# A change to a kernel

A Trainium2 kernel in Tile. Each change is traced through the code before it is run; then its result is given, and at the end why.

## The inputs

From the reference program:

~~~python
D_MODEL = 1024
BATCH = 1
SEQ = 2048
DEPTH = 1
CHUNK = 64
N_META = 16
D_MIX = D_MODEL
HEAD_DIM = 64
LRU_WIDTH = D_MIX // 4
LRU_HEADS = LRU_WIDTH // HEAD_DIM
CONV_A = 4
LRU_C = 8.0
FOX_WIDTH = D_MIX // 2
FOX_HEADS = FOX_WIDTH // HEAD_DIM
Q_BLOCK = 128
RWKV_WIDTH = D_MIX - LRU_WIDTH - FOX_WIDTH
RWKV_HEADS = RWKV_WIDTH // HEAD_DIM
W_RANK = 64
A_RANK = 64
G_RANK = 128
V_RANK = 32
GN_EPS = 64e-5
A_COLS = 2 * LRU_WIDTH
B_COLS = 3 * FOX_WIDTH + FOX_HEADS
C_COLS = 3 * RWKV_WIDTH + W_RANK + A_RANK + G_RANK
D_IN = A_COLS + B_COLS + C_COLS
C_SPLITS = (RWKV_WIDTH, 2 * RWKV_WIDTH, 3 * RWKV_WIDTH, 3 * RWKV_WIDTH + W_RANK, 3 * RWKV_WIDTH + W_RANK + A_RANK)
D_FF = 2816
CONV_F = 3
EPS = 1e-6
kernel_name = "hybrid_lru_fox_rwkv7_stream_block"
~~~

The reference program's inputs, by name, type and shape:

~~~text
x: float32 [1, 2048, 1024]
meta_tokens: float32 [16, 1024]
norm_mix_pre: float32 [1, 1024]
norm_mix_post: float32 [1, 1024]
norm_ffn_pre: float32 [1, 1024]
norm_ffn_post: float32 [1, 1024]
w_in: float32 [1, 1024, 3080]
w_out: float32 [1, 1024, 1024]
lru_conv_w: float32 [1, 4, 256]
lru_conv_b: float32 [1, 256]
lru_gate_a_w: float32 [1, 4, 64, 64]
lru_gate_a_b: float32 [1, 256]
lru_gate_x_w: float32 [1, 4, 64, 64]
lru_gate_x_b: float32 [1, 256]
lru_lambda: float32 [1, 256]
fox_f_bias: float32 [1, 8]
rwkv_mu: float32 [1, 1024]
rwkv_w0: float32 [1, 256]
rwkv_w_up: float32 [1, 64, 256]
rwkv_a0: float32 [1, 256]
rwkv_a_up: float32 [1, 64, 256]
rwkv_g_up: float32 [1, 128, 256]
rwkv_v0: float32 [0, 256]
rwkv_v_down: float32 [0, 256, 32]
rwkv_v_up: float32 [0, 32, 256]
rwkv_k_k: float32 [1, 256]
rwkv_k_a: float32 [1, 256]
rwkv_r_k: float32 [1, 4, 64]
rwkv_ln_w: float32 [1, 256]
rwkv_ln_b: float32 [1, 256]
ffn_up: float32 [1, 1024, 5632]
ffn_conv: float32 [1, 3, 5632]
ffn_down: float32 [1, 2816, 1024]
~~~

## The kernel

This version passes the check below. Parts that the changes do not touch are left out, as marked.

~~~python
from contextlib import ExitStack, nullcontext
import concourse.bass as bass
import concourse.tile as tile
from concourse import mybir
from concourse.masks import make_identity
from concourse._compat import with_exitstack
F32 = mybir.dt.float32
F32R = mybir.dt.float32r
BF16 = mybir.dt.bfloat16
I32 = mybir.dt.int32
AF = mybir.ActivationFunctionType
ALU = mybir.AluOpType
AX = mybir.AxisListType
PSUM = bass.MemoryType.PSUM
DRAM = bass.MemoryType.DRAM
P = 128
D = 1024
KD = D // P
META = 16
SEQ = 2048
# ... lines 21 to 26 left out
NFF = FF // P
# ... lines 28 to 31 left out
        self.ctx = ctx
# ... lines 33 to 39 left out
    def n(self, s):
        self.uid += 1
        return f"{s}_{self.uid}"
# ... lines 43 to 57 left out
    for _ in range(3):
# ... lines 59 to 61 left out
def rstd_from(nc, v, ss, width, apart=False):
    stt = nc.vector.scalar_tensor_tensor
    ms, hx, y, t = (v[:, i : i + 1] for i in range(4))
# ... lines 65 to 67 left out
    for _ in range(3):
# ... lines 69 to 72 left out
        stt(t, y, hx, y, op0=ALU.mult, op1=ALU.mult)
# ... lines 74 to 79 left out
    nc.scalar.activation(y, sums[0], AF.Sqrt, scale=1.0 / width, bias=ms)
    nc.vector.reciprocal(y, y)
    return y
def rstd_of(core, v, src, width, junk):
    ss = v[:, 4:5]
    if core.root:
        half = width // 2
        sums = ss, v[:, 5:6]
# ... lines 88 to 91 left out
    core.nc.scalar.activation(junk, src, AF.Square, accum_out=ss)
    return rstd_from(core.nc, v, ss, width, core.apart)
def norm_transpose(core, pools, psum, src, rows, gain, pieces):
# ... lines 95 to 97 left out
    junk = pools["st"].tile([P, D], BF16, tag="stv", name=core.n("xj"), bufs=1)
# ... lines 99 to 102 left out
def transpose_split(core, psum, xt, rows, pieces):
    nc = core.nc
    for k0 in range(0, KD, 4):
# ... lines 106 to 110 left out
        ks = slice(k0, k0 + 4)
# ... lines 112 to 120 left out
def load_parts(core, raws, src, hi, lo):
    pool, tag, bufs = raws
    raw = pool.tile(list(hi.shape), F32, tag=tag, name=core.n("raw"), bufs=bufs)
    core.loaded = core.nc.sync.dma_start(raw[:], src)
    core.nc.scalar.activation(hi, raw[:], AF.Copy)
    core.nc.vector.tensor_tensor(lo, raw[:], hi, op=ALU.subtract)
def mm3(nc, out, ah, al, bh, bl, first, last, more=False):
# ... lines 128 to 131 left out
    tiles = [(0, META)] + [(META + P * i, P) for i in range(SEQ // P)]
    cuts = ((0, 4, 7), (7, 10, 13), (13, 15, 17))[part]
    return [tiles[a:e] for a, e in zip(cuts, cuts[1:])]
def w_in_norm(core, pools, psum, x, meta, gain, part):
    blocks = []
    for b, tl in enumerate(w_in_tokens(part)):
        t0 = tl[0][0]
# ... lines 139 to 142 left out
    for t0, n, tl, hi, lo in blocks:
        for s, rows in tl:
            src = meta if s < META else x[s - META : s - META + rows, :]
# ... lines 146 to 149 left out
def w_in_weights(core, pools, w_in, c0, scr, part):
    if part == 0:
        src = w_in[:, c0 : c0 + P].rearrange("(k p) c -> p k c", p=P)
        pair = split_load(core, pools["w"], (pools["nt"], "nt_x", None), src, [P, KD, P], "w")
    else:
        pair = [pools["w"].tile([P, KD, P], F32R, tag=s, name=core.n(s)) for s in ("wh", "wl")]
    for t, kept in zip(pair, w_in_kept(scr, c0)):
        t = t[:].rearrange("p k c -> p (k c)").bitcast(F32)
        core.loaded = core.nc.sync.dma_start(*((kept, t) if part == 0 else (t, kept)))
    return pair
def w_in_step(core, pools, psum, weights, block, kind, c0, scr):
# ... lines 161 to 163 left out
    t0, n, tl, hi, lo = block
# ... lines 165 to 183 left out
    def turn():
        r0 = c0 - 1536
        pt = psum.tile([P, 4, P], F32, tag="mm", name=core.n("psv"))
        for i, (s, rows) in enumerate(tl):
# ... lines 188 to 216 left out
    for t0, n, tl, hi, lo in blocks:
# ... lines 218 to 227 left out
def w_in_part(core, pools, psum, w_in, blocks, scr, part):
# ... lines 229 to 231 left out
    waiting = [None]
    def step(*args):
        after = w_in_step(core, pools, psum, *args, scr)
        if waiting[0]:
            waiting[0]()
        waiting[0] = after
# ... lines 238 to 242 left out
    last = [(w_in_weights(core, pools, w_in, c0, scr, part), kind, c0) for kind, c0 in units[-2:]]
# ... lines 244 to 247 left out
def scratch(tc, ctx, core):
    dr = ctx.enter_context(tc.tile_pool(name="scr", bufs=1, space=DRAM))
    scr = {
# ... lines 251 to 260 left out
        "part": dr.tile([SEQ, D], F32, name="scr_part"),
# ... lines 262 to 267 left out
        scr[s] = dr.tile([512, T], F32, name="scr_" + s)
# ... lines 269 to 277 left out
    core.future = c.tile([META, META], F32, name="future")
    core.futureb, core.identb = (c.tile([P, P], BF16, name=s) for s in ("futureb", "identb"))
# ... lines 280 to 285 left out
    core.ones_row = c.tile([1, P], F32, name="ones_row")
    nc.vector.memset(core.ones_row[:], 1.0)
    core.ccol = c.tile([P, NKT, NH], F32, name="ccol")
    nc.vector.memset(core.ccol[:], 0.0)
    core.cref = c.tile([P, NKT, NH], F32, name="cref")
    core.ncref = c.tile([1, NKT, NH], F32, name="ncref")
    core.ctail = c.tile([NH, META], F32, name="ctail")
    nc.vector.memset(core.ctail[:], 0.0)
    core.ones_col = c.tile([P, 1], F32R, name="ones_col")
    nc.vector.memset(core.ones_col[:].bitcast(F32), 1.0)
    core.ones_64 = c.tile([META, 64], F32, name="ones_64")
    nc.vector.memset(core.ones_64[:], 1.0)
    core.ones_8 = c.tile([NH, 1], F32, name="ones_8")
    nc.vector.memset(core.ones_8[:], 1.0)
def gate_block(core, R, f_bias, scr, tl):
    nc = core.nc
    t0, n = tl[0][0], sum(r for _, r in tl)
    if t0 == 0:
        core.fb = core.const.tile([NH, 1], F32, name="fb")
# ... lines 305 to 347 left out
class Attn:
    ONES = 1
    def __init__(self, core, pool, psum, more, scr):
        self.core, self.pool, self.psum, self.more, self.scr = core, pool, psum, more, scr
# ... lines 352 to 354 left out
        self.pending, self.loads, self.steps, self.beside = None, [], [], iter(())
# ... lines 356 to 391 left out
    def keys(self, h, nt):
        nc, scr = self.nc, self.scr
        n = META + P * (nt - 1)
        r = slice(64 * h, 64 * h + 64)
        if n <= KHALF:
            i, half = divmod(self.place, 2)
# ... lines 398 to 415 left out
    def maxima(self, h, b, keys):
        nc, core, scr = self.nc, self.core, self.scr
        k1, k2, v1 = keys
        r = slice(64 * h, 64 * h + 64)
        t0, n, ref = META + 512 * b, 512, 4 * b
# ... lines 421 to 432 left out
        for i, (qo, rows, prior) in enumerate(qt):
            for ci in range(len(MAX_CUTS) - 1):
# ... lines 435 to 437 left out
                ps, last = self.mx(), e == prior + rows
# ... lines 439 to 465 left out
        nc, core, scr = self.nc, self.core, self.scr
        tt = nc.vector.tensor_tensor
# ... lines 468 to 474 left out
        for t, r0, src in ((k2, 0, "kh"), (q3, 0, "qh"), (k1, 0, "kh"), (k1, 64, "kl"), (q1, 0, "qh"), (q1, 64, "qh"), (q2, 0, "ql")):
# ... lines 476 to 526 left out
    def weights(self, h, b, keys, queries, fill):
        nc, core, scr = self.nc, self.core, self.scr
        k1, k2, v1 = keys
        q1, q2, bias = queries
        t0, n = META + 512 * b, 512
# ... lines 532 to 537 left out
        sums, done = {}, 0
        def group_scores(group):
            nonlocal done
            out = []
            for jj in range(0, len(group), 2):
# ... lines 543 to 546 left out
                for j, rows, c0, mw, mo in group[jj : jj + 2]:
                    w, ks = n - c0, P * j
# ... lines 549 to 554 left out
                    last = nc.scalar.activation(p[:rows, :w], ps[:rows, :w], AF.Exp, bias=bias[:rows, j : j + 1])
                    if mw:
                        last = nc.gpsimd.affine_select(
# ... lines 558 to 562 left out
        def group_values(group, ps_, start, end):
            if start:
                sums["po"] = self.psum.tile([P, 512], F32, tag="pv", name=core.n("po"), bufs=1)
                sums["acc"] = self.t([P, 512], "acc")
            po, acc = sums["po"], sums["acc"]
            for i, ((p, _), (j, rows, c0, mw, mo)) in enumerate(zip(ps_, group)):
                at = 64 * (i % 2)
# ... lines 570 to 594 left out
        def ending(po, acc):
# ... lines 596 to 605 left out
            rb = []
# ... lines 607 to 653 left out
        for half, bs in enumerate(((0, 1), (2, 3))):
# ... lines 655 to 671 left out
        for _ in self.beside:
            pass
        for _, _, f in self.later:
            f()
def columns(core, pool, psum, vecs, name, out=None):
# ... lines 677 to 680 left out
    at = 0
    rows = pool.tile([P, P], F32, tag="colrows", name=core.n("rows"))
    todo = list(vecs)
    done = 0
    while todo:
# ... lines 686 to 691 left out
        if at == P or not todo:
# ... lines 693 to 696 left out
            at = 0
# ... lines 698 to 703 left out
CH = 64
# ... lines 705 to 782 left out
class Rwkv:
# ... lines 784 to 789 left out
        self.core, self.pool, self.dpool, self.psum, self.epsum = core, pool, dpool, psum, epsum
        self.scr, self.k = scr, k
# ... lines 792 to 796 left out
        return self.psum.tile([P, 512], F32, tag="at", name=self.core.n("rps"), bufs=2)
# ... lines 798 to 811 left out
    def block(self, b):
# ... lines 813 to 817 left out
        tt = nc.vector.tensor_tensor
        stt = nc.vector.scalar_tensor_tensor
        flat = lambda t: t.rearrange("p c t -> p (c t)")
        half = lambda t, p: t[:, p * nch : (p + 1) * nch]
# ... lines 822 to 833 left out
        for rows, s, out in ((slice(0, 64), "w0_h", sig), (slice(64, 128), "a0_h", av)):
# ... lines 835 to 854 left out
        tt(sig, cs, sig, op=ALU.subtract)
# ... lines 856 to 889 left out
    def chunks(self, b, nch, sg, rav, bk, wc, bon):
        nc, k, core = self.nc, self.k, self.core
        tt = nc.vector.tensor_tensor
# ... lines 893 to 914 left out
        parts = 2 if nblk == 64 else 1
# ... lines 916 to 936 left out
        np_ = nblk * parts
        ix = self.t([P, 256], "ix")
        x3 = ix[:np_, : 16 * jw].rearrange("p (j s) -> p j s", s=16)
        nc.vector.tensor_copy(ix[:np_, : 16 * jw], k["unit"][parts][:np_, :])
        nc.vector.memset(ia[:np_, 0:256:17], 1.0)
        a3 = ia[:np_].rearrange("p (s t) -> p t s", t=16)
        tmp = self.t([P, 256], "itmp")
        for t in range(1, 16):
            m3 = tmp[:np_, : jw * (t + 1)].rearrange("p (j s) -> p j s", s=t + 1)
            nc.gpsimd.tensor_tensor(m3, x3[:, :, : t + 1], a3[:, t : t + 1, : t + 1].to_broadcast([np_, jw, t + 1]), op=ALU.mult)
            nc.vector.tensor_reduce(x3[:, :, t : t + 1], m3, axis=AX.X, op=ALU.add)
        dxv = dx[:ni].rearrange("i q (u j) s -> u (i q) (j s)", u=parts)
        for q in range(parts):
# ... lines 950 to 1034 left out
        gain = self.ps().rearrange("p (c a t) -> p c a t", a=2, t=64)
        for c in range(nch):
            for h in range(2):
                for p in range(2):
                    j = 2 * (p * nch + c) + h
                    nc.tensor.matmul(
                        gain[64 * h : 64 * h + 64, c, p], sc[:, j, 0:64], w3[:, j, 0:64],
                        start=c == 0 and p == 0, stop=False, skip_group_check=True,
                    )
        for c in range(nch):
            for h in range(2):
                hs = slice(64 * h, 64 * h + 64)
                for p in range(2):
                    nc.tensor.matmul(
                        gain[hs, c, p], gt[hs, p * nch + c], st[hs, c, p], start=False, stop=True,
                        skip_group_check=True,
                    )
            nc.vector.tensor_copy(st[:, c + 1], gain[:, c])
# ... lines 1053 to 1055 left out
        R_ = min(P, CH * nch)
# ... lines 1057 to 1060 left out
        on = og[:R_, 0:4].rearrange("p j t -> p (j t)")[:, : 256 * ntl].rearrange("p (q a t) -> p q a t", a=2, t=P)
        fo = og[:, 8:12].rearrange("p j t -> p (j t)")[:, : 2 * CH * nch].rearrange("p (a t) -> p a t", a=2)
        sm = self.t([P, 4, ntl * 2, 2], "gsm")
        mean, ss, r1, t0 = (sm[:R_, i] for i in range(4))
        v4 = lambda t: t.rearrange("p q a h t -> p (q a) h t")
        for h in range(2):
# ... lines 1067 to 1088 left out
            tt(v4(od)[:, :, h], pv, mh.to_broadcast([R_, 2 * ntl, 64]), op=ALU.subtract)
# ... lines 1090 to 1092 left out
        rsqrt(nc, r1, ss, t0)
# ... lines 1094 to 1098 left out
        for p in range(2):
# ... lines 1100 to 1108 left out
            nc.scalar.activation(
                fo[:, p], ps[:, :n], AF.Identity,
                scale=k["ln_w"][:, p : p + 1], bias=k["ln_b"][:, p : p + 1],
            )
            tt(fo[:, p], fo[:, p], bon[:, p * nch : (p + 1) * nch].rearrange("p c t -> p (c t)"), op=ALU.add)
            tt(fo[:, p], fo[:, p], pg[:, :n], op=ALU.mult)
        t0 = self.start(b) + a
        nc.sync.dma_start(
            self.scr["mix"][768:1024, t0 : t0 + n - a].rearrange("(p r) t -> r p t", r=P), fo[:, :, a:n]
        )
        yield
def lru_consts(core, pool, psum, w):
# ... lines 1121 to 1137 left out
    e, s, s2, acc, t, pos = (v[:, i] for i in range(6))
# ... lines 1139 to 1143 left out
    nc.vector.tensor_tensor(s2, s, s, op=ALU.mult)
    nc.vector.memset(acc, 1.0 / 17)
    for d in (15, 13, 11, 9, 7, 5, 3, 1):
        nc.vector.tensor_tensor(acc, acc, s2, op=ALU.mult)
# ... lines 1148 to 1159 left out
def lru_block(core, R, scr, k, b):
    nc = core.nc
    t0 = max(0, Rwkv.start(b))
    n = min(T, Rwkv.start(b + 1)) - t0
    c0 = PAD + t0
    tt = nc.vector.tensor_tensor
# ... lines 1166 to 1168 left out
    def raw(row, a):
        t = R.t([P, 260], "lraw", bufs=2)[:, : c0 + n - a]
        nc.sync.dma_start(t, scr["p"][row : row + P, a : c0 + n])
        return t
    for p in range(2):
# ... lines 1174 to 1193 left out
        tt(u, al, al, op=ALU.mult)
# ... lines 1195 to 1203 left out
        tt(y, y, ya, op=ALU.mult)
# ... lines 1205 to 1207 left out
        nc.sync.dma_start(scr["mix"][P * p : P * p + P, t0 : t0 + n], u)
        yield
class Banks:
    def __init__(self, core, pools):
        self.core, self.pools, self.wide, self.turn = core, pools, False, -1
    def next(self):
        if not self.wide:
            pool, tag, n = self.pools[-2]
        else:
            self.turn += 1
            ring = [p for p in self.pools for _ in range(p[2])]
            pool, tag, n = ring[self.turn % len(ring)]
        return pool.tile([P, 512], F32, tag=tag, name=self.core.n("pswo"), bufs=n)
def w_out_split(core, pool, w_out, scr):
    for k in range(KD):
        hi, lo = (pool.tile([P, D], F32R, tag="nt_x", name=core.n("wo")) for _ in range(2))
        load_parts(core, (pool, "nt_x", None), w_out[k * P : (k + 1) * P, :], hi[:], lo[:])
        for i, t in enumerate((hi, lo)):
            core.nc.sync.dma_start(scr["wo"][k, i], t[:].bitcast(F32))
        yield
def w_out_load(core, pool, scr):
    nc = core.nc
    wh = pool.tile([P, KD, D], F32R, tag="woh", name="woh", bufs=1)
    wl = pool.tile([P, KD, D], F32R, tag="wol", name="wol", bufs=1)
    for k in range(KD):
        for i, t in enumerate((wh, wl)):
            nc.sync.dma_start(t[:, k].bitcast(F32), scr["wo"][k, i])
    return wh, wl
def w_out_tile(core, pool, psum, scr, w, x, meta, gain, s, rows, v):
# ... lines 1237 to 1241 left out
    load_parts(core, (pool, "wr", 1), mixed, mh[:, :, :rows], ml[:, :, :rows])
    xt = pool.tile([P, D], F32, tag="wx", name=core.n("wx"))
    nc.sync.dma_start(xt[:rows], meta[s : s + rows, :] if s < META else x[s - META : s - META + rows, :])
    halves = []
    for c in range(2):
# ... lines 1247 to 1250 left out
        halves.append(ps)
    junk = [mh[:, 4 * c : 4 * c + 4].rearrange("p k t -> p (k t)") for c in range(2)]
    add_normed(core, pool, halves, rows, gain, xt, junk)
    nc.sync.dma_start(scr["h"][s : s + rows, :], xt[:rows])
    return xt, rstd_of(core, v[:rows], xt[:rows], D, mh[:rows].rearrange("p k t -> p (k t)"))
def add_normed(core, pool, halves, rows, gain, x, junk):
    nc = core.nc
    v = pool.tile([P, 8], F32, tag="rs2", name=core.n("rs2"))
    s0, s1 = v[:rows, 4:5], v[:rows, 5:6]
    for c, acc in ((0, s0), (1, s1)):
        nc.scalar.activation(junk[c][:rows], halves[c][:rows], AF.Square, accum_out=acc)
    if core.root:
        r1 = rstd_root(core, v[:rows], (s0, s1), D)
    else:
        nc.vector.tensor_tensor(s0, s0, s1, op=ALU.add)
        r1 = rstd_from(nc, v[:rows], s0, D, core.apart)
    for c in range(2):
        cs = slice(512 * c, 512 * c + 512)
        y = halves[c][:rows]
        nc.vector.scalar_tensor_tensor(y, y, r1, gain[:rows, cs], op0=ALU.mult, op1=ALU.mult)
        nc.vector.tensor_tensor(x[:rows, cs], x[:rows, cs], y, op=ALU.add)
def add_scaled(core, pool, halves, gain, x, junk):
    nc = core.nc
    v = pool.tile([P, 8], F32, tag="rs2", name=core.n("rs2"))
    sums = v[:, 4:5], v[:, 5:6]
    for y, acc in zip(halves, sums):
        nc.scalar.activation(junk, y, AF.Square, accum_out=acc)
    for c, y in enumerate(halves):
        nc.vector.tensor_tensor(y, y, gain[:, 512 * c : 512 * c + 512], op=ALU.mult)
    r1 = rstd_root(core, v, sums, D)
    for c, y in enumerate(halves):
        xc = x[:, 512 * c : 512 * c + 512]
        nc.vector.scalar_tensor_tensor(xc, y, r1, xc, op0=ALU.mult, op1=ALU.add)
HALO = 2
FFN_TILES = [(0, HALO)] + [(HALO + P * i, P) for i in range(SEQ // P)]
FBLK = 342
# ... lines 1287 to 1289 left out
PRODUCTS = {
    "p1": ("g0", "a0", "x"), "p5": ("s1", "t1", "y"), "p6": ("s2", "t2", "x"), "p3": ("s4", "b1", "y"),
    "p7": ("s3", "t3", "x"), "p2": ("g1", "a1", "z"), "p4": ("v1", "t4", "x"),
}
OPERANDS = list(PRODUCTS.values())
def ffn_norm(core, pool, psum, scr, s, rows, rs, gain, quarters, sup):
    nc = core.nc
    xt = pool.tile([P, D], F32, tag="nt_x", name=core.n("xt"))
    t0 = s + META - HALO
    nc.sync.dma_start(xt[:rows], scr["h"][t0 : t0 + rows, :])
    nc.vector.scalar_tensor_tensor(xt[:rows], xt[:rows], rs[:rows], gain[:rows], op0=ALU.mult, op1=ALU.mult)
    for half in range(2):
        ps = psum.tile([P, 4, P], F32, tag="mm", name=core.n("pst"))
        for k in range(HK):
            k0 = P * (HK * half + k)
            nc.tensor.transpose(ps[:, k, :rows], xt[:rows, k0 : k0 + P], core.ident[:rows, :rows])
        for i, blk in enumerate("ab"):
            b0 = FBLK * (2 * sup + i)
            a, e = max(s, b0), min(s + rows, b0 + FN)
            if a < e:
                core.evac(quarters[f"{blk}{half}"][:, :, a - b0 : e - b0], ps[:, :, a - s : e - s])
QUARTERS = ("a0", "a1", "b0", "b1", "t1", "t2", "t4")
def ffn_quarters(core, pool, sup):
    t = pool.tile([P, len(QUARTERS), HK, FN], F32, tag="q", name=core.n("q"))
    q = {s: t[:, i] for i, s in enumerate(QUARTERS)}
    used = SEQ + HALO - FBLK * (2 * sup + 1)
    if used < FN:
        for s in ("b0", "b1"):
            core.nc.gpsimd.memset(q[s][:, :, used:], 0.0)
    return q
def ffn_sums(core, q, after=nullcontext):
    q["t3"] = q["b0"]
    for k in range(HK):
        for o, x, y in (("t1", "b0", "a0"), ("t2", "b1", "t1"), ("t3", "b1", "b0"), ("t4", "a1", "t2")):
            with after():
                core.nc.gpsimd.tensor_tensor(q[o][:, k], q[x][:, k], q[y][:, k], op=ALU.subtract)
            yield
def split(core, hi, lo, src, eng=None):
    core.nc.scalar.activation(hi, src, AF.Copy)
    (eng or core.nc.vector).tensor_tensor(lo, src, hi, op=ALU.subtract)
def ffn_operand(core, pools, q, i):
    core.slot = (getattr(core, "slot", -1) + 1) % len(pools)
    t = pools[core.slot].tile([P, 2, HK, FN], F32R, tag="xo", name=core.n("xo"))
    split(core, t[:, 0], t[:, 1], q[OPERANDS[i][1]])
    return t
SUMS = ("s2", "s4", "s3", "s1")
def up_sums(core, pool, w_up, scr, js):
    nc = core.nc
    tt = nc.gpsimd.tensor_tensor
    n = HK // 2
    for j, z in ((j, n * i) for j in js for i in range(2)):
# ... lines 1341 to 1345 left out
        tt(v1, v0, v1, op=ALU.add)
        for o, x, y in ((v0, g0, v0), (g0, v1, g0), (g1, g1, g0)):
            tt(o, x, y, op=ALU.subtract)
# ... lines 1349 to 1351 left out
def down_sums(core, raws, w_down, scr, after):
    nc = core.nc
    for k in range(DOWN_PAIRS):
        l0, r0, l1, r1 = q = [raws.tile([P, 512], F32, tag="uq", name=core.n("ds")) for _ in range(4)]
        for i, t in enumerate(q):
            at = P * (2 * k + i // 2)
            nc.sync.dma_start(t[:], w_down[at : at + P, 512 * (i % 2) : 512 * (i % 2) + 512])
        for i, (o, x, y) in enumerate(((l0, r0, l0), (r0, r1, r0), (r1, r1, l0), (l1, l1, r1))):
            with after():
                nc.gpsimd.tensor_tensor(o[:], x[:], y[:], op=ALU.subtract)
            yield
        for i, t in enumerate(q):
            nc.sync.dma_start(scr["ds"][k, :, 512 * i : 512 * i + 512], t[:])
SUM_OF = {"s1": ("v0", "v1", ALU.add), "s2": ("s1", "g0", ALU.subtract), "s4": ("g1", "s2", ALU.subtract),
          "s3": ("g0", "v0", ALU.subtract)}
class UpWeights:
    def __init__(self, core, raws, ring, w_up, scr, j, sup):
        self.core, self.raws, self.ring, self.w_up, self.scr, self.j = core, raws, ring, w_up, scr, j
        self.own = sup == 0 and j not in EARLY
        self.raw = {s: self.load(s) for s in ("g0", "v0", "v1", "g1")} if self.own else {}
    def new(self):
        return self.raws.tile([P, HK, P], F32, tag="uq", name=self.core.n("uq"))
    def load(self, s):
        raw, j = self.new(), self.j
        if s in SUMS:
            src = self.kept(s)
        else:
            r0, c0 = 512 * int(s[1]), FF * (s[0] == "v") + P * j
            src = self.w_up[r0 : r0 + 512, c0 : c0 + P].rearrange("(k p) c -> p k c", p=P)
        self.core.nc.sync.dma_start(raw[:], src)
# ... lines 1382 to 1385 left out
    def operand(self, i):
        core, s = self.core, OPERANDS[i][0]
        if not self.own:
            raw = self.load(s)
        elif s in SUMS:
            x, y, op = SUM_OF[s]
            raw = self.raw[s] = self.raw["v0"] if s == "s3" else self.new()
            core.nc.gpsimd.tensor_tensor(raw[:], self.raw[x][:], self.raw[y][:], op=op)
            core.nc.sync.dma_start(self.kept(s), raw[:])
        else:
            raw = self.raw[s]
        self.ring.append(self.ring.pop(0))
        t = self.ring[-1].tile([P, 2, HK, P], F32R, tag="uw", name=core.n("uw"))
        split(core, t[:, 0], t[:, 1], raw[:], core.nc.gpsimd if i in POOLED[self.own] else None)
# ... lines 1400 to 1411 stand in the diff
    nc = core.nc
    tt, stt = nc.vector.tensor_tensor, nc.vector.scalar_tensor_tensor
    turn = 1
    units = [(sup, j) for sup in range(SUPERS) for j in range(NFF)]
    ahead = UpWeights(core, raws, ring, w_up, scr, 0, 0)
    ws = [ahead.operand(i) for i in range(7)]
    xs = [tokens(0, i) for i in range(7)]
    def conv(src, u, j, n):
        y = pool.tile([P, FBLK], F32, tag="uy", name=core.n("uy"), bufs=UY)
        cc = u * NFF + j
        core.taken = nc.scalar.activation(y[:, :n], src[:, 2 : n + 2], AF.Copy, scale=cw[:, 88 + cc : 89 + cc])
        for i in (1, 0):
            core.conved = stt(
                y[:, :n], src[:, i : n + i], cw[:, 44 * i + cc : 44 * i + cc + 1], y[:, :n], op0=ALU.mult, op1=ALU.add
# ... lines 1426 to 1429 left out
    def ending(g, v, j, b0, n):
        core.pooled = nc.gpsimd.tensor_tensor(v[:, :n], g[:, :n], v[:, :n], op=ALU.mult)
        nc.sync.dma_start(scr["ff"][P * j : P * j + P, b0 : b0 + n], v[:, :n])
    for at, (sup, j) in enumerate(units):
        b0 = [FBLK * (2 * sup + i) for i in range(2)]
        n = [min(FBLK, SEQ - b) for b in b0]
        s = lambda tag: pool.tile([P, FN], F32, tag=tag, name=core.n(tag), bufs=1 if tag == "u2" else 2)[:]
        between(sup, j)
        more = at + 1 < len(units)
        if more:
            ahead = UpWeights(core, raws, ring, w_up, scr, *units[at + 1][::-1])
        ws_next, bank = [], {}
        turn ^= 1
        for i, (name, (_, _, at_)) in enumerate(PRODUCTS.items()):
            w, x = ws[i], xs[i]
            first = at_ not in bank
            if first:
                bank[at_] = banks[turn].tile([P, 512], F32, tag="up", name=core.n("psu"))[:, :FN]
            ps = bank[at_]
            for k in range(HK):
                mm3(nc, ps, w[:, 0, k], w[:, 1, k], x[:, 0, k], x[:, 1, k], first and k == 0, k == HK - 1, not first)
            if j == NFF - 1 and more:
                xs[i] = tokens(sup + 1, i)
            if more:
                ws_next.append(ahead.operand(i))
# ... lines 1455 to 1463 left out
            elif name == "p3":
# ... lines 1465 to 1470 left out
            elif name == "p2":
# ... lines 1472 to 1474 left out
                ending(gb, vb, j, b0[1], n[1])
            else:
                src = ps
                if not more:
                    src = s("ga")
                    nc.scalar.activation(src, ps, AF.Copy)
                va = conv(src, 1, j, n[0])
                ending(ga, va, j, b0[0], n[0])
        ws = ws_next
DOWN_PRODUCTS = {
    "p1": ("a0", "l0"), "p5": ("s1", "t1"), "p7": ("s3", "t3"), "p6": ("s2", "t2"), "p2": ("a1", "l1"),
    "p3": ("s4", "r1"), "p4": ("b1", "t4"),
}
DOWN_SIDE = ("a0", "b1", "a1", "s1", "s2", "s3", "s4")
DOWN_PAIRS = NFF // 2 - 1
DOWN_CUT = DOWN_PAIRS // 2
def down_visits(pairs):
    for half in range(2):
        for pair in range(pairs):
            first = DOWN_CUT * pair // pairs + DOWN_CUT * half
            yield half, pair, range(first, first + DOWN_CUT)
DOWN_SUMS = ("t1", "t3", "t4", "t2")
DOWN_POOLED = (2, 5)
def down_operands(core, raw, slot, w_down, scr, k, some=range(len(DOWN_PRODUCTS))):
    out, of = [], list(DOWN_PRODUCTS.values())
    for i in some:
        s, t = of[i][1], raw()
        if s in DOWN_SUMS:
            a = 512 * DOWN_SUMS.index(s)
            src = scr["ds"][k, :, a : a + 512]
        else:
            r0, c0 = P * (2 * k + int(s[1])), 512 * (s[0] == "r")
            src = w_down[r0 : r0 + P, c0 : c0 + 512]
        core.nc.sync.dma_start(t, src)
        hl = slot()
        split(core, hl[:, 0], hl[:, 1], t, core.nc.gpsimd if i in DOWN_POOLED else None)
        out.append(hl)
    return out
class Down:
# ... lines 1514 to 1543 stand in the diff
                mm3(nc, ps[name][:], *side[s], wk[:, 0], wk[:, 1], k == ks[0], last)
        if rest:
            ps["rb"] = self.bank()
            rest, side = rest(), self.side(DOWN_PAIRS, pair)
            for name, s, c in (("p2", "a", 0), ("p3", "a", 512), ("p4", "b", 0), ("rb", "b", 512)):
                for i in range(2):
                    wh, wl = (rest[i][:, j, c : c + 512] for j in range(2))
                    mm3(nc, ps[name][:], *side[f"{s}{i}"], wh, wl, name == "rb" and i == 0, i == 1)
        la, rb, lb, u2, ra = (
            pool.tile([P, 512], F32, tag=s, name=core.n(s))[:]
            for pool, s in zip(self.epool, ("la", "rb", "lb", "u2", "ra"))
        )
        tt = nc.vector.tensor_tensor
        core.copied = nc.scalar.activation(la, ps["p1"][:], AF.Copy)
        nc.scalar.activation(rb, ps["p5"][:], AF.Copy)
        nc.scalar.activation(lb, ps["p7"][:], AF.Copy)
        tt(u2, la, ps["p6"][:], op=ALU.add)
        tt(ra, u2, rb, op=ALU.add)
# ... lines 1562 to 1592 stand in the diff
LATE = 8
HELD = 7, 8
class Beside:
    def __init__(self, pace):
        self.pace, self.due, self.gens = pace, 0.0, []
    def add(self, gen):
        self.gens.append(gen)
    def step(self):
        while self.gens:
            try:
                next(self.gens[0])
                return True
            except StopIteration:
                self.gens.pop(0)
        return False
    def advance(self):
        self.due += self.pace if self.gens else 0.0
        while self.due >= 1.0:
            self.due -= 1.0
            if not self.step():
                break
    def finish(self):
        while self.step():
            pass
def recurrences(core, R, lk, f_bias, scr, blocks, part):
# ... lines 1618 to 1620 left out
    for b in ((0, 1, 2), (3, 4, 5), (6, 7, 8))[part]:
        gen = R.block(b)
        while next(gen) != R.SOLVED:
# ... lines 1624 to 1627 left out
_INS = [
# ... lines 1629 to 1631 left out
    "rwkv_r_k", "rwkv_ln_w", "rwkv_ln_b", "ffn_up", "ffn_conv", "ffn_down",
]
_OUTS = [((1, SEQ, D), "float32")]
@with_exitstack
def hybrid_block_kernel(ctx: ExitStack, tc: tile.TileContext, args, out):
    a = {s: v[0] if s != "meta_tokens" else v for s, v in args.items()}
    nc = tc.nc
    core = Core(tc, ctx)
    scr = scratch(tc, ctx, core)
# ... lines 1641 to 1643 left out
    def run(gen):
        for _ in gen:
            pass
    def pool(es, name, bufs, **kw):
        return es.enter_context(tc.tile_pool(name=name, bufs=bufs, **kw))
    right = {"side": "right"}
    early = {"reuse_waits": "tile"}
    def spread(pl, vec, name):
        t = pl.tile([P, D], F32, tag=name, name=name)
        nc.sync.dma_start(t[:], vec.rearrange("(o n) -> o n", o=1).broadcast_to([P, D]))
# ... lines 1654 to 1656 left out
    with ExitStack() as p1:
        core.const = pool(p1, "const1", 1)
# ... lines 1659 to 1664 left out
        with ExitStack() as p1a:
# ... lines 1666 to 1668 left out
            sums = up_sums(core, pool(p1a, "us", 1), a["ffn_up"], scr, EARLY)
            split_out = w_out_split(core, pools["nt"], a["w_out"], scr)
            following = w_in_norm(core, pools, ps_mm, x, meta, g_pre, 0)
            for part in range(3):
                blocks = following
                if part == 0:
# ... lines 1675 to 1678 left out
                units = w_in_part(core, pools, ps_mm, a["w_in"], blocks, scr, part)
                for _ in range(READY if part == 0 else 0):
                    next(units)
                if part == 0:
                    attn_consts(core)
                    rk = rwkv_consts(
                        core, gp, ps_ae,
                        {
                            s[5:]: (v.rearrange("h d -> (h d)") if s == "rwkv_r_k" else v)
                            for s, v in a.items() if s.startswith("rwkv_")
# ... lines 1689 to 1701 left out
                for i, _ in enumerate(units, READY + 1 if part == 0 else 1):
                    if i == READY + 1:
                        beside.add(recurrences(core, R, lk, a["fox_f_bias"], scr, blocks, part))
                    beside.advance()
                    if part and (i % 2 == 0 or part == 1 and i > 1):
                        with tc.issue_after(core.loaded.ins):
                            next(split_out if i % 2 else sums, None)
                run(sums) if part == 2 else None
                if part < 2:
                    following = w_in_norm(core, pools, ps_mm, x, meta, g_pre, part + 1)
        beside.finish()
        for _ in R.ending:
            pass
        rec.close()
        p2 = ExitStack()
        ps_wo = [pool(p2, "ps_wo", 2, space=PSUM, **right)]
        with ExitStack() as p1b:
            more = pool(p1b, "ps_more", 1, space=PSUM, **right, **early)
            at = Attn(core, pool(p1b, "ap", 2, **early), pool(p1b, "ps_at", 1, space=PSUM), more, scr)
# ... lines 1721 to 1731 stand in the diff
        xo = [pool(p3, f"xo{i}", 1, **early) for i in range(3)]
        tiles = [
            [(i, f, r) for i, (f, r) in enumerate(FFN_TILES) if f < FBLK * 2 * s + FBLK + FN and f + r > FBLK * 2 * s]
            for s in range(SUPERS)
        ]
        rs = {}
        with p2:
            ps_wo.append(pool(p2, "ps_wo2", 1, space=PSUM, **right))
            banks = Banks(core, [(ps_f[0], "up", 3), (ps_wo[0], "wo", 2), (ps_wo[1], "wo", 1)])
            g_post = spread(pool(p2, "gpost", 1, **right), a["norm_mix_post"], "g_post")
            wp = pool(p2, "wp", 2, **right)
            core.apart = True
            w = w_out_load(core, wp, scr)
            todo = list(tiles[0])
            quarters = {0: ffn_quarters(core, qp, 0)}
            for i, (f, rows) in enumerate(FFN_TILES):
                with tc.issue_after(at.steps[-2].ins) if i in HELD else nullcontext():
                    _, rs[i] = w_out_tile(
# ... lines 1750 to 1753 left out
                if i >= LATE and todo:
                    q, f, rows = todo.pop(0)
                    ffn_norm(core, np_, ps_n, scr, f, rows, rs[q], g_fpre, quarters[0], 0)
                    if not todo:
                        run(ffn_sums(core, quarters[0]))
        ps_f.append(pool(p3, "ps_f1", 3, space=PSUM, **early))
        uw += [pool(p3, "uw1", UWB, **early)] * UWB
        xo += [pool(p3, f"xo{i}", 1, **early) for i in range(3, XO)]
        up = pool(p3, "up", 2, **early)
        sums, ws, down = [iter(())], {}, []
        def slot():
            down.append(down.pop(0))
            home = down[-1]
            return home.tile([P, 2, 512], F32R, tag="dw", name=core.n("dw")) if hasattr(home, "tile") else home
        def between(sup, j):
            for _ in range(1 + (j % 4 == 3) if sup else 0):
                next(later, None)
            sup += 1
            if j == 1 and sup < SUPERS:
                quarters[sup] = ffn_quarters(core, qp, sup)
                todo[:] = tiles[sup]
# ... lines 1775 to 1782 stand in the diff
                    k = DOWN_FROM.index(j)
                    some = range(min(len(DOWN_PRODUCTS), len(down) - len(DOWN_PRODUCTS) * k))
                    ws[k] = down_operands(core, raw, slot, a["ffn_down"], scr, k, some)
            elif todo:
                q, f, rows = todo.pop(0)
                ffn_norm(core, np_, ps_n, scr, f, rows, rs[q], g_fpre, quarters[sup], sup)
                if not todo:
                    sums.append(ffn_sums(core, quarters[sup], lambda: tc.issue_after(core.pooled.ins)))
            else:
                for _ in range(2):
                    next(sums[-1], None)
        later = down_sums(core, tmp, a["ffn_down"], scr, lambda: tc.issue_after(core.pooled.ins))
        ffn_up(
            core, tmp, uw, up, ps_f, a["ffn_up"], cw, scr, between,
            lambda sup, i: ffn_operand(core, xo, quarters[sup], i),
        )
# ... lines 1799 to 1812 stand in the diff
        ended = core.taken.ins, core.conved.ins
        def weights(c):
            have = ws.setdefault(c, [])
# ... lines 1816 to 1822 stand in the diff
            return have
# ... lines 1824 to 1843 stand in the diff
    import concourse.tile as _tile
    from concourse import mybir as _mybir
    from concourse.bass_utils import run_bass_kernel_spmd as _run
    nc = _bacc.Bacc("TRN2", target_bir_lowering=False, num_devices=1, dynamic_dma_scratch_size=2048)
    arrays, args = {}, {}
    for name in _INS:
        a = _np.ascontiguousarray(inputs[name])
        arrays[f"in_{name}_dram"] = a
        args[name] = nc.dram_tensor(
            f"in_{name}_dram", a.shape, _mybir.dt.from_np(a.dtype), kind="ExternalInput"
        ).ap()
    shape, dtype = _OUTS[0]
    out = nc.dram_tensor("out_0_dram", shape, _mybir.dt.from_np(_np.dtype(dtype)), kind="ExternalOutput").ap()
    with _tile.TileContext(nc, schedule_with_timeline_sim=True) as tc:
# ... lines 1858 to 1860 left out
~~~

## The check

Each version is built for the chip and then run in the instruction-level simulator with its race detector on. The run must end, and the outputs must be finite and agree with the reference within bounds. A version can fail by a data race, a semaphore race, a deadlock, NaN or inf, wrong values, a read of memory that it has not written, or a refusal by the build. The simulator fills memory that was never written with NaN and refuses most reads of bytes that still belong to an earlier tile. Tile gives a tile its slot at its first write; tiles of one tag take their slots in the order in which the code first writes them, while other ready work may be reordered; a deadlock over slots is found when the kernel is built.

## Change 1, to the kernel above

~~~diff
--- before.py
+++ after.py
@@ -1400,12 +1400,15 @@
         return t
 EARLY = range(1, NFF, 2)
 POOLED = (3, 6), (6,)
-DOWN_KEPT, DOWN_NORM = 9, 3
-DOWN_SLOTS = 5, 9, 8
-DOWN_TURNS = (2, 3), (0, 5), (1, 9), (2, 5)
+DOWN_KEPT = 9
+DOWN_SLOTS = 5, 7, 1, 2, 10
+DOWN_TURNS = (3, 2), (4, 5), (0, 5), (4, 5), (1, 7), (2, 1)
 DOWN_FROM = 13, 17
-DOWN_HELD = 4
+DOWN_HELD = 2, 4
 DOWN_REST = 6
+DOWN_AHEAD = 2
+DOWN_STORED = 5
+DOWN_PARTS, DOWN_NORMS, DOWN_OUT = 2, 5, 7
 DOWN_RAWS = 8
 UWA, UWB, XO, UY, RAWS = 4, 6, 8, 6, 10
 def ffn_up(core, raws, ring, pool, banks, w_up, cw, scr, between, tokens):
@@ -1514,30 +1517,46 @@
     def __init__(self, core, spool, fpool, epool, psum, scr, gain, out):
         self.core, self.spool, self.fpool, self.epool, self.psum = core, spool, fpool, epool, psum
         self.scr, self.gain, self.out = scr, gain, out
+        self.sides, self.due = 0, []
+    def after(self, sides, fn):
+        self.due.append((self.sides + sides, fn))
     def side(self, k, pair):
         core, nc = self.core, self.core.nc
         u = self.fpool.tile([P, 8, P], F32, tag="u", name=core.n("u"))
         src = self.scr["ff"][2 * P * k : 2 * P * (k + 1), 2 * P * pair : 2 * P * (pair + 1)]
-        nc.sync.dma_start(u[:, 0:4].rearrange("p (j i) t -> p j (i t)", j=2), src.rearrange("(j p) t -> p j t", p=P))
+        load = nc.sync.dma_start(
+            u[:, 0:4].rearrange("p (j i) t -> p j (i t)", j=2), src.rearrange("(j p) t -> p j t", p=P)
+        )
         if k == DOWN_PAIRS:
             fo = self.fpool.tile([P, 2, 4, P], F32R, tag="fo", name=core.n("fo"))
             split(core, fo[:, 0], fo[:, 1], u[:, 0:4])
-            return {s: (fo[:, 0, i], fo[:, 1, i]) for i, s in enumerate(("b0", "a0", "b1", "a1"))}
-        tt = nc.gpsimd.tensor_tensor
-        b0, a0, b1, a1, s1, s2, s3, s4 = (u[:, i] for i in range(8))
-        tt(s1, b0, b1, op=ALU.add)
-        tt(s2, s1, a0, op=ALU.subtract)
-        tt(s3, a0, b0, op=ALU.subtract)
-        tt(s4, a1, s2, op=ALU.subtract)
-        fo = self.fpool.tile([P, 2, 7, P], F32R, tag="fo", name=core.n("fo"))
-        split(core, fo[:, 0], fo[:, 1], u[:, 1:8])
-        return {s: (fo[:, 0, i], fo[:, 1, i]) for i, s in enumerate(DOWN_SIDE)}
+            side = {s: (fo[:, 0, i], fo[:, 1, i]) for i, s in enumerate(("b0", "a0", "b1", "a1"))}
+        else:
+            tt = nc.gpsimd.tensor_tensor
+            b0, a0, b1, a1, s1, s2, s3, s4 = (u[:, i] for i in range(8))
+            tt(s1, b0, b1, op=ALU.add)
+            tt(s2, s1, a0, op=ALU.subtract)
+            tt(s3, a0, b0, op=ALU.subtract)
+            tt(s4, a1, s2, op=ALU.subtract)
+            fo = self.fpool.tile([P, 2, 7, P], F32R, tag="fo", name=core.n("fo"))
+            split(core, fo[:, 0], fo[:, 1], u[:, 1:8])
+            side = {s: (fo[:, 0, i], fo[:, 1, i]) for i, s in enumerate(DOWN_SIDE)}
+        self.sides += 1
+        while self.due and self.due[0][0] <= self.sides:
+            with core.tc.issue_after(load.ins):
+                self.due.pop(0)[1]()
+        return side
+    def finish(self):
+        while self.due:
+            self.due.pop(0)[1]()
     def bank(self):
         return self.psum.tile([P, 512], F32, tag="dn", name=self.core.n("psd"))
-    def pair(self, pair, ks, weights, rest=None):
+    def pair(self, pair, ks, weights, ahead, rest=None):
         core, nc = self.core, self.core.nc
         ps = {s: self.bank() for s in DOWN_PRODUCTS}
-        for k in ks:
+        for i, k in enumerate(ks):
+            if i == DOWN_AHEAD:
+                self.due.insert(0, (self.sides + 1, ahead))
             side, w = self.side(k % DOWN_PAIRS, pair), weights(k)
             for (name, (s, _)), wk in zip(DOWN_PRODUCTS.items(), w):
                 last = k == ks[-1] and not (rest and name in ("p2", "p3", "p4"))
@@ -1562,31 +1581,42 @@
         tt(rb, rb, lb, op=ALU.add)
         tt(lb, lb, u2, op=ALU.add)
         tt(rb, rb, u2, op=ALU.add)
-        for i, row in enumerate(((lb, rb), (la, ra)) if rest else ()):
-            t0 = P * (2 * pair + i)
-            pt = self.spool.tile([P, D], F32, tag="hx", name=core.n("pt"))
-            nc.sync.dma_start(pt[:], self.scr["part"][t0 : t0 + P, :])
-            for c, y in enumerate(row):
-                nc.gpsimd.tensor_tensor(y, y, pt[:, 512 * c : 512 * c + 512], op=ALU.add)
         for y, name in ((la, "p2"), (ra, "p3"), (lb, "p4"), (rb, "rb")):
             if name in ps:
                 tt(y, y, ps[name][:], op=ALU.add)
         return (la, ra), (lb, rb), u2
-    def first(self, pair, ks, weights):
-        nc = self.core.nc
-        for i, halves in zip((1, 0), self.pair(pair, ks, weights)):
+    def first(self, pair, ks, weights, ahead):
+        core, nc = self.core, self.core.nc
+        a, b, _ = self.pair(pair, ks, weights, ahead)
+        def store(i, halves):
             t0 = P * (2 * pair + i)
             for c, y in enumerate(halves):
-                self.core.stored = nc.sync.dma_start(self.scr["part"][t0 : t0 + P, 512 * c : 512 * c + 512], y)
-    def second(self, pair, ks, weights, rest):
+                core.stored = nc.sync.dma_start(self.scr["part"][t0 : t0 + P, 512 * c : 512 * c + 512], y)
+        self.after(DOWN_STORED, lambda: store(1, a))
+        self.after(DOWN_STORED, lambda: store(0, b))
+    def second(self, pair, ks, weights, ahead, rest):
         core, nc = self.core, self.core.nc
-        a, b, junk = self.pair(pair, ks, weights, rest)
-        for i, halves in ((1, a), (0, b)):
-            t0 = P * (2 * pair + i)
-            hx = self.spool.tile([P, D], F32, tag="hx", name=core.n("hx"))
-            nc.sync.dma_start(hx[:], self.scr["h"][META + t0 : META + t0 + P, :])
-            add_scaled(core, self.spool, halves, self.gain, hx, junk)
-            nc.sync.dma_start(self.out[t0 : t0 + P, :], hx[:])
+        a, b, junk = self.pair(pair, ks, weights, ahead, rest)
+        rows = [(P * (2 * pair + i), halves) for i, halves in ((1, a), (0, b))]
+        sums = {}
+        def parts():
+            for t0, halves in rows:
+                pt = self.spool.tile([P, D], F32, tag="hx", name=core.n("pt"))
+                nc.sync.dma_start(pt[:], self.scr["part"][t0 : t0 + P, :])
+                for c, y in enumerate(halves):
+                    nc.gpsimd.tensor_tensor(y, y, pt[:, 512 * c : 512 * c + 512], op=ALU.add)
+        def norms():
+            for t0, halves in rows:
+                hx = self.spool.tile([P, D], F32, tag="hx", name=core.n("hx"))
+                nc.sync.dma_start(hx[:], self.scr["h"][META + t0 : META + t0 + P, :])
+                add_scaled(core, self.spool, halves, self.gain, hx, junk)
+                sums[t0] = hx
+        def stores():
+            for t0, hx in sums.items():
+                nc.sync.dma_start(self.out[t0 : t0 + P, :], hx[:])
+        self.after(DOWN_PARTS, parts)
+        self.after(DOWN_NORMS, norms)
+        self.after(DOWN_OUT, stores)
 READY = 13
 PACE = 2.0
 WIDE = (0, 5)
@@ -1721,11 +1751,11 @@
             pool(p1b, "pad", 1, **right).tile([P, 24832], F32, name="pad")
             at.run(pool(p1b, "mt", 1, **right, **early))
     qp = pool(ctx, "qp", 1, **early)
-    np_ = pool(ctx, "np", DOWN_NORM, **early)
     gf = pool(ctx, "gf", 1, **early)
     with ExitStack() as p3:
         ps_n = pool(p3, "ps_n", 2, space=PSUM, **early)
         ps_f = [pool(p3, "ps_f0", 3, space=PSUM, **early)]
+        np_ = pool(p3, "np", 3, **early)
         tmp = pool(p3, "tmp", RAWS, **early)
         g_fpre = spread(gf, a["norm_ffn_pre"], "g_fpre")
         uw = [pool(p3, "uw0", UWA, **early)] * UWA
@@ -1775,8 +1805,7 @@
             elif j == 1:
                 kept = qp.tile([P, DOWN_KEPT, 2, 512], F32R, tag="q", name=core.n("qd"))
                 down.extend(kept[:, i] for i in range(DOWN_KEPT))
-                for pl, tag in [(np_, "nt_x")] * DOWN_NORM + [(gf, "g_fpre")]:
-                    down.append(pl.tile([P, 2, 512], F32R, tag=tag, name=core.n("kd"))[:])
+                down.append(gf.tile([P, 2, 512], F32R, tag="g_fpre", name=core.n("kd"))[:])
             elif sup == SUPERS:
                 if j in DOWN_FROM:
                     raw = lambda: tmp.tile([P, 512], F32, tag="uq", name=core.n("raw"))[:]
@@ -1799,14 +1828,14 @@
     with ExitStack() as p4:
         ps_d = pool(p4, "ps_d", 8, space=PSUM, **early)
         dpf = pool(p4, "dpf", 2, **early)
+        dwr = pool(p4, "dwr", DOWN_RAWS, **early)
         dpe = pool(p4, "dpe0", 1, **early)
         g_fpost = dpe.tile([P, D], F32, tag="gain", name="g_fpost")
         dpo = pool(p4, "dpo", 2, **early)
         dws = [pool(p4, f"dw{i}", n, **early) for i, n in enumerate(DOWN_SLOTS[:2])]
         dpe = [dpe] * 2 + [pool(p4, "dpe1", 1, **early)] * 3
         dwn = pool(p4, "dwn", 1, **early)
-        dwr = pool(p4, "dwr", DOWN_RAWS, **early)
-        dws.append(pool(p4, "dw2", DOWN_SLOTS[2], **early))
+        dws += [pool(p4, f"dw{i + 2}", n, **early) for i, n in enumerate(DOWN_SLOTS[2:])]
         down[:0] = [dws[i] for i, n in DOWN_TURNS for _ in range(n)]
         steps = Down(core, dpo, dpf, dpe, ps_d, scr, g_fpost, out)
         pairs = SEQ // (2 * P)
@@ -1816,7 +1845,7 @@
             if len(have) < len(DOWN_PRODUCTS):
                 raw = lambda: dwr.tile([P, 512], F32, tag="dq", name=core.n("raw"))[:]
                 with ExitStack() as behind:
-                    for ins in ended if c < DOWN_HELD else ():
+                    for ins in ended if c in range(*DOWN_HELD) else ():
                         behind.enter_context(tc.issue_after(ins))
                     some = range(len(have), len(DOWN_PRODUCTS))
                     have += down_operands(core, raw, slot, a["ffn_down"], scr, c % DOWN_PAIRS, some)
@@ -1824,20 +1853,24 @@
         rest = []
         def last():
             return rest
-        for half, pair, ks in down_visits(pairs):
+        visits = list(down_visits(pairs))
+        for (half, pair, ks), following in zip(visits, visits[1:] + visits[-1:]):
+            def ahead(pair=pair, half=half, ks=ks, last=following[2][-1]):
+                if last not in ks:
+                    weights(last)
+                if half == 0 and pair == DOWN_REST:
+                    for i in range(2):
+                        rest.append(dwn.tile([P, 2, D], F32R, tag=f"r{i}", name=core.n("dwn")))
+                        at = P * (2 * DOWN_PAIRS + i)
+                        load_parts(core, (dpo, "hx", None), a["ffn_down"][at : at + P, :], rest[i][:, 0], rest[i][:, 1])
             if half == 0:
-                steps.first(pair, ks, weights)
+                steps.first(pair, ks, weights, ahead)
                 if pair == 1:
                     gain = a["norm_ffn_post"].rearrange("(o n) -> o n", o=1).broadcast_to([P, D])
                     nc.sync.dma_start(g_fpost[:], gain)
-                if pair == DOWN_REST:
-                    with tc.issue_after(core.copied.ins), tc.issue_after(core.stored.ins):
-                        for i in range(2):
-                            rest.append(dwn.tile([P, 2, D], F32R, tag=f"r{i}", name=core.n("dwn")))
-                            at = P * (2 * DOWN_PAIRS + i)
-                            load_parts(core, (dpo, "hx", None), a["ffn_down"][at : at + P, :], rest[i][:, 0], rest[i][:, 1])
             else:
-                steps.second(pair, ks, weights, last)
+                steps.second(pair, ks, weights, ahead, last)
+        steps.finish()
 def kernel(**inputs):
     import numpy as _np
     import concourse.bacc as _bacc
~~~

### Trace

1. Hunks in order.
 - Constants: `DOWN_NORM` goes. `DOWN_SLOTS`/`DOWN_TURNS` are redrawn, `DOWN_HELD` becomes a pair, and offsets for deferred work appear.
 - `Down.__init__`/`after`/`side`/`finish`: a counter `sides` and a list `due`. Due functions run inside `side()` under `issue_after(load.ins)`.
 - `pair`: takes `ahead`, queued at trip 2. The part add leaves it.
 - `first`/`second`: stores, part adds, norms and output stores become deferred closures over `la, ra, lb, rb, u2`.
 - Pools: `np_` moves into `p3`, its three slots leave `down`, `dwr` moves earlier, and `dws` becomes five pools.
 - `weights`: the hold covers chunks 2 and 3 only.
 - Visit loop: pairs each visit with its follower. The load of `rest` moves into `ahead`.

2. Ring size. `NFF` = 2816/128 = 22, so `DOWN_PAIRS` = 10 and `DOWN_CUT` = 5. `down` first holds 9 kept slots and 1 `gf` slot. At j=13, `min(7, 10)` gives 7 operands for chunk 0; at j=17, `min(7, 10 - 7)` gives 3 for chunk 1. Ten rotations of a ten-entry list restore its order. The turns then prepend 2+5+5+5+7+1 = 25 entries. Per pool: dw0 5, dw1 7, dw2 1, dw3 2, dw4 5+5 = 10, equal to `DOWN_SLOTS` 5, 7, 1, 2, 10. The ring is 35 = 5 chunks of 7.

3. Which slots each chunk takes. Chunk 1's last four: dw3 ×2, dw4 ×2. Chunk 2: dw4 ×3, dw0 ×4. Chunk 3: dw0 ×1, dw4 ×5, dw1 ×1. Chunk 4: dw1 ×6, dw2 ×1. That uses all 25. Chunk 5 takes kept 0–6, which were chunk 0's; chunk 6 takes kept 7–8, gf, dw3 ×2, dw4 ×2, which were chunk 1's. Pool rotation within dw4 agrees with ring order although its entries stand in two places.

4. Does `ahead` overwrite a chunk still needed? With 8 pairs, `first = DOWN_CUT * pair // pairs + DOWN_CUT * half` gives 0,0,1,1,2,3,3,4, then 5,5,6,6,7,8,8,9. Each step is at most 1. In visit 1 (0–4) the follower ends at 5, so `weights(5)` runs inside the side of trip 2. The matmuls of trips 0 and 1 are traced by then, and trip 0 held chunk 0's last read. Middle: visit 7 (4–8) fetches 9 over chunk 4, its own trip 0. Last growth: visit 14 (8–12) fetches 13 over 8. Visit 15 is paired with itself, so `last not in ks` is false. The new write always follows the old chunk's final read in the trace, and Tile has a WAR to order.

5. Are chunks requested in ascending order? Visit 0's `ahead` does nothing since 4 is in 0–4, so chunks 1–4 come through `weights(k)`. Afterwards 5, 6, … 13 come one at a time, and the later `weights(k)` finds seven. `c % DOWN_PAIRS` still maps 10–13 to 0–3. The ring order of step 3 holds.

6. Deferred list in half 0. Visit 0 ends with sides = 5 and queues two stores at 10. Visit 1 at trip 2 has sides = 7, inserts (8, ahead) at the head, and the same side call pops it. At trip 4 sides = 10 and both stores run. `la`, `rb`, `lb`, `u2`, `ra` have one buffer each; visit 1's tiles are requested only after its five trips, hence after those stores are traced. Visit 7 ends at 40, and its stores run at 45, trip 4 of visit 8.

7. Half 1 needs a corrected count, because `self.side(DOWN_PAIRS, pair)` adds a sixth side. Visit 8 runs 40→46. Its parts fall at 48 (trip 1 of visit 9), norms at 51 (trip 4), stores at 53 (trip 0 of visit 10). Visit 9 ends at 52 with parts at 54. At trip 2 of visit 10 `ahead` is inserted at 55. Could the head insertion hide an earlier item? Everything due at or below 54 has already been popped, so no. Norms, the last user of `halves` and `junk`, precede the next `la … u2` tiles.

8. The `hx` tag has two buffers in `dpo`. The sequence is parts (2), norms (2), next parts (2). Norms tiles live until `stores`, at 53, traced before parts at 54. The pt tiles are dead after their gpsimd adds, traced before the norms loads. Each request follows the last reader of what it replaces. In half 0 only the two `rest` raws use the tag, in visit 6, whose `half == 0 and pair == DOWN_REST` holds once; `rest` is therefore filled before visit 8 reads it.

9. Can the new edges close a cycle? `issue_after(load.ins)` binds SP instructions of the deferred work behind a load traced earlier. That load waits for `u` two sides back, whose readers are the adds and split; the split waits for an `fo` slot, hence for earlier matmuls. Those wait for PSUM banks freed by the previous ending, which waits for stores or norms of the visit before. Every edge points backwards. Weight raws (8 slots for 7 loads) drain through splits that wait on trip-0 matmuls, also earlier. No loop is found.

10. Part data and arithmetic. Pair 7's part is stored in visit 8 and read after visit 15 by `finish`; pair 0's is stored in visit 1 and read in visit 9. Each read of `scr["part"]` is traced later than its write. `a` goes to row block 1 and `b` to block 0, in both halves. The part is now added after `ps[name]` instead of before, which changes rounding only. `finish` runs visit 15's parts, norms and stores in order.

11. Operand legality. `nc.gpsimd.tensor_tensor(y, y, pt…)` touches SBUF tiles only, and the Trainium skill on PSUM bars GpSimd from PSUM alone. `add_scaled` is unchanged. A DMA's completion is not implied by queue order, as the Trainium skill's DMA page says; the part read and hx accesses depend on tracked tiles, not on SP order.

12. Names. `ahead` shadows `last` and `at` locally only; outer `last` is still the function given to `second`. `DOWN_NORM` has no remaining printed use. `core.tc` is set, if at all, in left-out lines of `Core`, whose constructor receives `tc`; nothing printed contradicts it.

13. Space. `np_` leaves the outer scope, 3 × 4 KiB, and `dw` grows from 22 to 25 slots of 4 KiB, so the total in `p4` is level. In `p3` the same 12 KiB merely sits after `gf`. All `np_` uses are inside `p3`.

14. Dropping the hold for chunk 1's remainder lets its splits be scheduled earlier. They write dw3/dw4 over possible `p3` memory. Those pools carry `early`, and the earlier tiles' accesses are traced first, so dependencies rather than the hold protect the bytes.

15. Weighing. No fault was met. The riskiest new access is chunk f+5 written during the visit that still reads chunk f; `if i == DOWN_AHEAD` at trip 2, after trip 0's matmuls, closes it. What remains is the unseen `core.tc` and slot scheduling at the p3/p4 border. The forecast is a pass.

Verdict before the run: it passes the check (chance of passing: 83 in 100).

### Result

The version passed the check. It also gave the right result on a Trainium2 chip.

## Why change 1 passed

A near version deadlocked:

~~~text
DeadlockException: Deadlock detected!
Tile dw_5002_29669 (needed by I-29670, InstActivation from kernel.py::1328) is waiting for a slot of tag 'dw' of pool 'dw0' (bufs=5); all of that tag's slots are held by dw_4852_28794, dw_4854_28799, dw_4856_28804, dw_4858_28809, dw_5000_29664.
Tile fo_5048_30003 (needed by I-30004, InstActivation from kernel.py::1328) is waiting for a slot of tag 'fo' of pool 'dpf' (bufs=2); all of that tag's slots are held by fo_5032_29916, fo_5046_29969.
Tile u_5069_30102 (needed by I-30103, InstDMACopy from kernel.py::1527) is waiting for a slot of tag 'u' of pool 'dpf' (bufs=2); all of that tag's slots are held by u_5047_29997, u_5049_30027.
[cut]
~~~

From that version to this one:

~~~diff
--- before.py
+++ after.py
@@ -1408,5 +1408,5 @@
 DOWN_REST = 6
 DOWN_AHEAD = 2
-DOWN_STORED = 6
+DOWN_STORED = 5
 DOWN_PARTS, DOWN_NORMS, DOWN_OUT = 2, 5, 7
 DOWN_RAWS = 8
@@ -1856,6 +1856,7 @@
         visits = list(down_visits(pairs))
         for (half, pair, ks), following in zip(visits, visits[1:] + visits[-1:]):
-            def ahead(pair=pair, half=half, last=following[2][-1]):
-                weights(last)
+            def ahead(pair=pair, half=half, ks=ks, last=following[2][-1]):
+                if last not in ks:
+                    weights(last)
                 if half == 0 and pair == DOWN_REST:
                     for i in range(2):
~~~

The easiest break is the ring order. Each operand takes the next home through `down.append(down.pop(0))`, and the ring holds five chunks of seven, so each chunk lands on the homes of the chunk requested five earlier. This is safe only if chunks are requested in the order in which they are retired. `if last not in ks:` keeps that order: visits 0 and 1 both use chunks 0–4, so visit 0 fetches nothing ahead.

The near version called `weights(4)` there at trip 2, before chunks 2 and 3. The order became 0, 1, 4, 2, 3, 5, 6, 7. Chunk 4 then took three dw4 and four dw0 homes, and chunk 2 took the fifth dw0 home. In visit 4 (chunks 2–6) chunk 7 is fetched at trip 2 onto chunk 4's homes, while trip 2 and later visits still read chunk 4.

The message fits: `dw_4852` to `dw_4858` are likely chunk 4's four; `dw_5000` is likely chunk 7's first tile in `dw0` (its fourth operand, after three in dw4), in chunk 2's freed slot; `dw_5002` finds none. The rule is in the code, and the message confirms the blocked pool. The near version also had `DOWN_STORED = 6`; no run separates the two edits, but no blocked tile quoted belongs to the stores' tags (the message is cut).

The trace in hindsight. The forecast was right. Step 5 decided it, with the slot map of step 3 and the retirement order of step 4: "Visit 0's `ahead` does nothing since 4 is in 0–4", so chunks come in ascending order. Step 6 rightly found the stores at side 10, in trip 4 of visit 1, ahead of that visit's `la … u2` requests; with 6 they would fall at side 11, in visit 2.

Step 12 leaned on left-out lines for `core.tc`, and step 14 on the unprinted effect of `early`. The pass settles both doubts for this build, including slot scheduling at the p3/p4 border.

To carry over. When a change prefetches weights into a ring of homes, write out the request order over the first visits, repeated visits included, and check that each request lands on a chunk whose last read is already traced.
